# A change to a kernel

A Trainium2 kernel in raw Bass. Each change is traced through the code before it is run; then its result is given, and at the end why.

## The inputs

From the reference program:

~~~python
D_MODEL = 1024
BATCH = 1
SEQ = 256
DEPTH = 2
HEAD_DIM = 64
N_HEADS_A = 8
N_HEADS_B = 8
D_A = N_HEADS_A * HEAD_DIM
D_B = N_HEADS_B * HEAD_DIM
D_MIX = D_A + D_B
D_IN = 4 * D_A + 4 * D_B
SPLIT_POINTS = (D_A, 2 * D_A, 3 * D_A, 4 * D_A,
                4 * D_A + D_B, 4 * D_A + 2 * D_B, 4 * D_A + 3 * D_B)
DILATED_PATTERNS = ((128, 1), (512, 4), (2048, 16))
MOBA_BLOCK = 256
MOBA_TOPK = 3
MOBA_QCHUNK = 128
ROPE_THETA = 500000.0
ROPE_DIM = HEAD_DIM // 4
RMS_EPS = 1e-6
NEG_INF = -1e30
GRID_W = 64
CTX_LEN = 256
N_SUB = 3
D_FF = 2816
NA_HEADS = 8
NA_HEAD_DIM = 64
NA_KH = 8
NA_KW = 16
ML_HEADS = 4
ML_HEAD_DIM = 128
ML_CHUNK = 128
ROPE_THETA_2 = 10000.0
SG_CHUNK = 128
SG_WIDTH = 2048
SG_GROUPS = 8
NA_WIDTH = NA_HEADS * NA_HEAD_DIM
ML_WIDTH = ML_HEADS * ML_HEAD_DIM
MIX_WIDTH = NA_WIDTH + ML_WIDTH
N_GATES = 4 * ML_HEADS
P_EVEN = 3 * NA_WIDTH + 4 * ML_WIDTH + N_GATES
N_EVEN = (DEPTH + 1) // 2
N_ODD = DEPTH // 2
EPS = 1e-6
def setup_inputs(seed=0):
    out = dict(first_inputs(seed))
    for name, value in second_inputs(seed + 1).items():
        if name != "x":
            out[name + "_2"] = value
    return out
def setup_inputs(seed=0):
    import zlib
    import numpy as np
    out = dict(_drawn_inputs(seed))
    spreads = {}
    factors = {'pre_norm_gain': 3.022,
     'post_norm_gain': 3.651,
     'b_ada': 2.821,
     'b_mod_2': 2.726,
     'norm_g_2': 2.909,
     'na_rpb_2': 25.931,
     'ml_head_g_2': 22.818,
     'sg_ln_g_2': 8.0,
     'sg_ln_b_2': 41.68,
     'sg_b_s_2': 3.138}
    for name, (base, spread) in spreads.items():
        noise = np.random.default_rng([zlib.crc32(name.encode()), seed]).standard_normal(out[name].shape)
        drawn = base * np.exp(spread * noise) if base else spread * noise
        out[name] = jnp.asarray(drawn.astype(out[name].dtype))
    for name, factor in factors.items():
        out[name] = (out[name] * factor).astype(out[name].dtype)
    return out
~~~

## The kernel

This version passes the check below. Parts that the changes do not touch are left out, as marked.

~~~python
import itertools
from contextlib import ExitStack
import numpy as np
import concourse.bass as bass
from concourse import mybir
F32 = mybir.dt.float32
F32R = mybir.dt.float32r
I32 = mybir.dt.int32
ALU = mybir.AluOpType
ACT = mybir.ActivationFunctionType
AXX = mybir.AxisListType.X
D = 1024
# ... lines 13 to 26 left out
    def put(name, a):
        o, n = CO[name]
        c[:a.shape[0], o:o + n] = a.reshape(a.shape[0], n)
# ... lines 30 to 80 left out
        for kind, g in (("k", 1), ("v", 1), ("g", 0), ("g", 1)):
# ... lines 82 to 86 left out
    for kind in PROJ2:
# ... lines 88 to 102 left out
TG = {name: i for i, name in enumerate(TARGETS)}
# ... lines 104 to 130 left out
def high_buffers():
    where, before, held = [], [], {}
    for n in range(W_ALL):
        free = [b for b in range(NHI + NHX + 1) if b < NHI or b < NHI + NHX and (n < CTX_FROM or n >= W_MX + 30)
                or b == NHI + NHX and W_F00 <= n < W_MX]
        b = min(free, key=lambda b: (held.get(b, -1), b))
        where.append(b)
        before.append(max(held.get(b, -1), before[-1] if before else -1))
# ... lines 139 to 169 left out
def place_stream():
    kinds = ["base"] * NSLOT + ["arena"] * NARENA + ["ctx"] * NCTX + ["xc"] * NXC
    where, before, free, holder = {}, {}, [-2.0] * len(kinds), {}
    for item in stream_order():
# ... lines 174 to 177 left out
        where[item], before[item] = s, holder.get(s)
# ... lines 179 to 182 left out
class Signal:
    def __init__(self, name):
        self.name, self.sem, self.n, self.at, self.known = name, None, 0, {}, False
    def put(self, *what, by=1):
        self.n += by
        assert not self.known or self.at[what] == self.n, (self.name, what)
        assert self.known or what not in self.at, (self.name, what)
        self.at[what] = self.n
        return by
    def of(self, *what):
        return self.at[what] if self.known else self.at.get(what, 0)
# ... lines 194 to 199 left out
class Engine:
    def __init__(self, e):
        self.e, self.seen = e, {}
    def wait_ge(self, signal, value):
        if value > self.seen.get(signal.name, 0):
            self.seen[signal.name] = value
            self.e.wait_ge(signal.sem, value)
# ... lines 207 to 210 left out
    def act(self, out, a, f, **kw):
        return self.e.activation(out, a, f, **kw)
# ... lines 213 to 218 left out
    def stt(self, out, a, s, b, op0, op1):
        return self.e.scalar_tensor_tensor(out=out, in0=a, scalar=s, in1=b, op0=op0, op1=op1)
    def ttr(self, out, a, b, scale, op0, op1, accum, init):
        return self.e.tensor_tensor_reduce(out=out, in0=a, in1=b, scale=scale, scalar=init, op0=op0, op1=op1,
# ... lines 223 to 237 left out
        self.ap, self.till = ap, ()
# ... lines 239 to 247 left out
def build(nc, I, out):
    ctx = ExitStack()
    with ctx:
# ... lines 251 to 337 left out
        HI, LO, USED, ACC = signal("high_part"), signal("low_part"), signal("tile_used"), signal("product")
        TRP, SCO, PVS, GBC = signal("transposed"), signal("scores"), signal("weighted"), signal("gate_rows")
        AE, EX, SQ = signal("act_out"), signal("exp"), signal("squares")
        DE, SMX, RES, MOD = signal("dve_out"), signal("masked"), signal("residual"), signal("modulation")
# ... lines 342 to 351 left out
        def release(item):
            return (USED, USED.of(item[1])) if item[0] == "w" else (MOD, MOD.of("tile", item[1]))
# ... lines 354 to 359 left out
        BANK, ENDED = {}, {}
        def ended(*key):
            s, *what = ENDED.get(key, (USED, -1))
            return s, s.of(*what)
        def done(s, *what):
            return s, s.of(*what)
        def sp_program(e):
# ... lines 367 to 369 left out
            for n, item in enumerate(ORDER):
# ... lines 371 to 378 left out
                if late_slot(item):
                    e.wait_ge(*done(USED, W_MX + 35))
# ... lines 381 to 390 left out
        def act_tick(e, t, last=W_ALL - 1):
            while cursor["hi"] <= min(last, HSPLIT[t]):
# ... lines 393 to 397 left out
                if HPREV[n] >= 0:
                    e.wait_ge(*done(USED, HPREV[n]))
                e.act(HI_[HB[n]][:, :, :], ring[SLOT["w", n]][:, :, :], ACT.Copy).then_inc(HI.sem, HI.put(n))
# ... lines 401 to 410 left out
        def dve_vectors(e, t):
            for n in VT.get(t, ()):
                dve_vector(e, n)
        def dve_vector(e, n):
# ... lines 415 to 417 left out
            for x, (cb, target) in enumerate(to):
# ... lines 419 to 423 left out
                m = e.ttr(o, tile_[:, :, :], CB[cb][:, :].rearrange("p (k n) -> p k n", k=2), 1.0, ALU.mult, ALU.add,
# ... lines 425 to 442 left out
        def dve_first_end(e, c0, c1):
# ... lines 444 to 448 left out
            e.tt(m, m, both, ALU.add).then_inc(MOD.sem, MOD.put("a0sh", c1))
            e.wait_ge(MOD, MOD.n)
            e.tt(sc, sc, V("gain", c0, c1), ALU.mult).then_inc(MOD.sem, MOD.put("a0sc", c1))
        def dve_vector_end(e, target, c0, c1):
# ... lines 453 to 456 left out
            if kind == "sh":
                e.tt(m, m, V("bsh", s8 + c0, s8 + c1), ALU.add).then_inc(MOD.sem, MOD.put(target, c1))
                return
            e.wait_ge(*done(DE, "bsc"))
            e.tt(m, m, V("b" + kind, s8 + c0, s8 + c1), ALU.add).then_inc(MOD.sem, MOD.put(target, c1, "sum"))
# ... lines 462 to 484 left out
        def act_gate(e, target, g, *after):
            for nh in range(2):
# ... lines 487 to 489 left out
                e.act(g[:, nh * 512:(nh + 1) * 512], BANK["gate", target, nh].ap[:, :], ACT.Copy).then_inc(
# ... lines 491 to 496 left out
        def square(e, s, src, j, nh, sig, after):
# ... lines 498 to 500 left out
            e.act(XN[:, j, c], src[:, j, c], ACT.Square, accum_out=ssq[:, NS[s], j, nh:nh + 1], scale=1 / 32).then_inc(
# ... lines 502 to 509 left out
        def dve_mean(e, s, p, after):
# ... lines 511 to 514 left out
            e.stt(rstd[:, NS[s], js[0]:js[-1] + 1], q[:, :, 0], 1e-6, q[:, :, 1], ALU.add, ALU.add).then_inc(
# ... lines 516 to 522 left out
        def dve_normalize(e, s, p, src, after=(), halves=(0, 1)):
# ... lines 524 to 531 left out
        def act_first_rows(e):
            s = "a0"
            e.wait_ge(*done(PO, "rstd", s, 0))
            for h in range(2):
                c = slice(h * 512, (h + 1) * 512)
                for j in range(2):
                    e.act(XN[:, j, c], X[:, j, c], ACT.Copy, scale=rstd[:, NS[s], j:j + 1]).then_inc(
# ... lines 539 to 562 left out
        def act_turned(e, s, p, c2):
# ... lines 564 to 567 left out
            for h in range(2):
# ... lines 569 to 572 left out
                e.act(turned_rows(s, p, c2, h), src, ACT.Identity,
                      scale=mods[:, TG[n + "sc"], ch:ch + 1], bias=mods[:, TG[n + "sh"], ch:ch + 1]).then_inc(
                          AE.sem, AE.put("t", s, p, c2, h))
        def dve_turned(e, s, p, c2):
            n, w = MODS_OF[s], 128 * len(tokens(s, p))
            e.wait_ge(*done(TRP, "norm", s, p, c2))
            for h in range(2):
# ... lines 580 to 582 left out
                e.ts(turned_rows(s, p, c2, h), BANK["norm", s, p, c2].ap[:, h * w:(h + 1) * w],
                     mods[:, TG[n + "sc"], ch:ch + 1], mods[:, TG[n + "sh"], ch:ch + 1], ALU.mult, ALU.add).then_inc(
                         DE.sem, DE.put("t", s, p, c2, h))
        def act_first_chunk(e):
# ... lines 587 to 590 left out
            e.act(t[:, 1, :], BANK["norm", "a0", 0, 0].ap[:, 256:512], ACT.Identity, scale=mods[:, TG["a0sc"], 1:2],
                  bias=mods[:, TG["a0sh"], 1:2]).then_inc(AE.sem, AE.put("t", "a0", 0, 0, 1))
            e.wait_ge(AE, AE.n)
            e.act(h[:, 1, :], t[:, 1, :], ACT.Copy).then_inc(AE.sem, AE.put("hh", "a0", 0, 0))
        def dve_first_chunk(e):
# ... lines 596 to 599 left out
            e.ts(t, BANK["norm", "a0", 0, 0].ap[:, 0:256], mods[:, TG["a0sc"], 0:1], mods[:, TG["a0sh"], 0:1], ALU.mult,
                 ALU.add).then_inc(DE.sem, DE.put("chunk", "t"))
# ... lines 602 to 605 left out
        def act_high(e, s, p, c2, hfree):
# ... lines 607 to 610 left out
            e.act(h, t, ACT.Copy).then_inc(AE.sem, AE.put("hh", s, p, c2))
# ... lines 612 to 664 left out
        def pe_unit(e, t, key, parts, at, banks, which, ready, first, last, used=True, terms="hla"):
# ... lines 666 to 668 left out
            for x in which:
# ... lines 670 to 686 left out
                if x == which[-1] and used:
                    m.then_inc(USED.sem, USED.put(t))
                    if last:
                        ENDED[(*key, x)] = (USED, t)
# ... lines 691 to 703 left out
        def pe_transposes(e, key, src, c0, nch, ready, ring_, till, which=None):
# ... lines 705 to 718 left out
        def act_split(e, key, dst, nch, after, which=None):
            for c2 in range(nch // 2) if which is None else which:
# ... lines 721 to 723 left out
                e.act(dst[0][:, c2 * 2:c2 * 2 + 2, 0:256], pair(BANK[(*key, c2)]), ACT.Copy).then_inc(
                    AE.sem, AE.put(*key, c2))
        def dve_split(e, key, dst, nch, which=None):
# ... lines 727 to 737 left out
        vv = [carve(2816 + i * 3072 + 2048, 2, 512) for i in range(2)]
        sgt = [carve(8960 + i * 1024, 2, 512) for i in range(2)]
# ... lines 740 to 744 left out
        ENDS = [{12: ("q", 0), 13: ("k", 0), 14: ("v", 0), 15: ("q", 1), 19: ("k", 1), 23: ("v", 1), 27: ("g", 0), 31: ("g", 1)},
                {3: ("q", 0), 7: ("k", 0), 11: ("v", 0), 15: ("q", 1), 19: ("k", 1), 23: ("v", 1), 27: ("g", 0), 31: ("g", 1)}]
        B1 = [{13: [("tq", 0)], 14: [("tk", 0)], 28: [("gated", 0), ("y", 0)], 33: [("gate", 0)]},
# ... lines 748 to 750 left out
        for v in range(6):
            B1[0].setdefault((15, 17, 19, 21, 23, 24)[v], []).append(("A", v))
            B1[0].setdefault((24, 26, 28, 30, 32, 33)[v], []).insert(v == 0, ("B", v))
            B1[1].setdefault((10, 12, 14, 16, 18, 19)[v], []).append(("A", v))
            B1[1].setdefault((22, 24, 26, 28, 30, 31)[v], []).insert(0, ("B", v))
        B1[0][33] += [("gated", 1), ("y", 1)]
        for v in range(4):
            for l in range(2):
                B1[l].setdefault(((16, 18, 20, 22), (11, 13, 15, 17))[l][v], []).insert(0, ("r", (0, v)))
                B1[l].setdefault(((25, 27, 29, 31), (23, 25, 27, 29))[l][v], []).insert(0, ("r", (1, v)))
        for z in B1:
# ... lines 762 to 772 left out
        def pe_first_tiles(e):
# ... lines 774 to 776 left out
            for u, k in ((0, 0), (1, 0), (0, 1), (1, 1), (2, 0), (2, 1), (3, 0), (3, 1)):
# ... lines 778 to 792 left out
                if k:
                    m.then_inc(USED.sem, USED.put(u))
        def arena_free():
            return [done(MOD, "tile", 15), done(USED, 15)]
        TAIL1 = (34, 38)
        def pe_block1(e, l):
# ... lines 799 to 805 left out
            def items(u):
                for what, i in B1[l].get(u, ()):
# ... lines 808 to 818 left out
            for u in range(tail):
# ... lines 820 to 827 left out
                else:
                    parts, ready = HPARTS, hT_ready(s)
                    if u >= 32:
                        g = (u - 32) // 4
                        parts, ready = [cols_of(t) for t in yT[g]], split_ready("y", l, g)
                    if key[2] == "g":
                        pe_up(e, t0 + u, key, BANK[key], 1, 0, 256, at, ready, True, True, True)
                        pieces = ()
                    else:
                        pieces = ("hl", "a") if l == 0 and u in (4, 8, 12) else ("hla",)
                    for terms in pieces:
                        pe_unit(e, t0 + u, key, parts, at, BANK[key], (0, 1), ready, first, last and "a" in terms,
# ... lines 840 to 846 stand in the diff
                    key, at, first, last = b1_banks(l, u)
                    g = (u - 32) // 4
                    if first and j == 0:
                        BANK[key] = [AB.take() for _ in range(2)]
                    if l == 0 and j == 1 and u == 39:
                        pe_norm(e, "a1")
                    pe_unit(e, t0 + u, key, [cols_of(t) for t in yT[g]], at, BANK[key], (j,), split_ready("y", l, g),
                            first, last, used=j == 1)
                    if j == 0:
# ... lines 856 to 894 left out
        def pe_weigh(e, l, g, *heads):
# ... lines 896 to 903 left out
            for j in range(2):
                for h in heads:
                    po, o = 64 * (h % 2), h % 4 // 2 * 256
                    out = b.ap[po:po + 64, o + 128:o + 256] if j else b.ap[po:po + 64, o:o + 256]
                    m = e.mm(out, vv[g][:, j, h * 64:h * 64 + 64], PT[h % 3][:, j * 256:256 + j * 128], j == 0, j == 1)
# ... lines 909 to 919 left out
        def act_weighed(e, l, g, q):
# ... lines 921 to 924 left out
            e.act(y[:, q, g * 512:(g + 1) * 512], bank[7].ap[:, :], ACT.Copy).then_inc(AE.sem, AE.put("O", l, g, q))
        def act_shares(e, l, g, v):
            e.wait_ge(*done(DE, "recip", l, g, v))
            for h in (2 * v, 2 * v + 1):
                r, p = stat[:, l, g, h, :], PB[h % 3]
                e.act(p[:, 0:128], p[:, 0:128], ACT.Copy, scale=r[:, 2:3]).then_inc(AE.sem, AE.put("share", l, g, h, 0))
                e.act(p[:, 128:384], p[:, 128:384], ACT.Copy, scale=r[:, 3:4]).then_inc(AE.sem, AE.put("share", l, g, h))
        def act_weights(e, l, g, h):
# ... lines 933 to 937 left out
            e.act(PT[h % 3], BANK["P", l, g, h].ap[:, 0:384], ACT.Copy).then_inc(AE.sem, AE.put("PT", l, g, h))
        def act_exp(e, l, g, h):
            r, p = stat[:, l, g, h, :], PB[h % 3]
            e.wait_ge(*done(SMX, l, g, h))
            e.act(p[:, 0:128], p[:, 0:128], ACT.Exp, scale=-1.0, bias=r[:, 0:1], accum_out=r[:, 2:3]).then_inc(
                EX.sem, EX.put(l, g, h, 0))
            e.act(p[:, 128:384], p[:, 128:384], ACT.Exp, scale=-1.0, bias=r[:, 1:2], accum_out=r[:, 3:4]).then_inc(
# ... lines 945 to 949 left out
        def dve_scores(e, l, g, h):
# ... lines 951 to 957 left out
            e.ttr(p[:, 0:128], b.ap[:, 0:128], blk[:, g, 0:128], -0.125, ALU.add, ALU.min, m[:, 0:1],
                  3.0e38).then_inc(SMX.sem, SMX.put(l, g, h, 0))
            e.ttr(p[:, 128:384], b.ap[:, 128:384], blk[:, g, 128:384], -0.125, ALU.add, ALU.min, m[:, 1:2],
                  3.0e38).then_inc(SMX.sem, SMX.put(l, g, h))
        def dve_sums(e, l, g, v):
            r = stat[:, l, g, 2 * v:2 * v + 2, 2:4]
            e.wait_ge(*done(EX, l, g, 2 * v + 1))
            e.recip(r, r).then_inc(DE.sem, DE.put("recip", l, g, v))
        def gated_rows(g, q):
            return y[:, q, g * 512:(g + 1) * 512].rearrange("p (a b) -> p a b", a=2)
        def act_projected(e, l, kind, g):
            for j in range(2):
                key = ("p", l, kind, g, j)
                e.wait_ge(*ended(*key))
                b = BANK["p", l, kind, g][j]
                if kind in "qk":
                    if g:
# ... lines 975 to 982 stand in the diff
            w = [TM[0][:, i * 256:(i + 1) * 256] for i in range(2)]
            e.wait_ge(*done(AE, "p", l, kind, g, 1))
            e.wait_ge(*done(AE, "rcs"))
            e.wait_ge(DE, DE.n)
            for n in range(2):
                f = rcs[:, n, :, :].unsqueeze(2).to_broadcast([128, 2, 8, 16])
                e.tt(w[n].rearrange("p (j h d) -> p j h d", j=2, h=8), t12, f, ALU.mult).then_inc(
                    DE.sem, DE.put("rope", l, kind, g, n))
# ... lines 991 to 993 left out
            e.tt(o, a, b[:, :, ::-1, :], ALU.add).then_inc(DE.sem, DE.put("rope", l, kind, g))
        def product_rows(nh, j):
            return TM[nh] if j else SG[nh * 2]
        def edge(l):
            return ("a1", "m00")[l], [done(USED, W_B1[l] + 31)], f"post{l}"
        def cx_free():
            return [done(USED, CTX_FROM - 1), done(MOD, "tile", max(n for t, ns in VT.items() if t < CTX_FROM for n in ns))]
        def act_block1(e, l):
            s, t0 = f"a{l}", W_B1[l]
            if l == 0:
                act_first_rows(e)
                act_tick(e, 0, 0)
                for c2 in range(1, 4):
                    e.wait_ge(*done(TRP, "norm", s, 0, c2))
                    e.act(SG[c2][:, :], BANK["norm", s, 0, c2].ap[:, :], ACT.Copy).then_inc(AE.sem, AE.put("raw", c2))
# ... lines 1009 to 1014 left out
                    act_turned(e, s, 0, c2)
                    act_high(e, s, 0, c2, [])
                    act_tick(e, 4 * c2, 4 * c2 + 3)
                e.wait_ge(*done(LD["cst2"], 0))
                e.act(sel_r[:, :], C("sel")[0:40, :], ACT.Copy).then_inc(AE.sem, AE.put("sel"))
            for u in range((35, 38)[l]):
                if (l, u) != (0, 34):
                    act_tick(e, t0 + u)
# ... lines 1023 to 1033 stand in the diff
                        act_attention(e, l, "AB".index(what), i)
                    elif what in ("tq", "tk"):
                        k = what[1]
                        for c2 in range(2):
# ... lines 1038 to 1045 stand in the diff
                            e.wait_ge(*done(DE, "gated", l, i, q))
                            e.act(yT[i][0][:, 2 * q:2 * q + 2, :], gated_rows(i, q), ACT.Copy).then_inc(
                                AE.sem, AE.put("y", l, i, q))
                    elif what == "gate":
                        act_gate(e, f"a{l}gt", G[l])
                    elif what == "cx":
                        act_norm(e, "cx0", 0, cx_free(), (i,))
            act_edge1(e, l)
        def act_edge1(e, l):
            s, hfree, p = edge(l)
            def squares(j, some=(0, 1)):
                for nh in some:
                    e.wait_ge(*ended("o", l, nh, j))
                    e.act(product_rows(nh, j)[:, :], BANK["o", l, nh][j].ap[:, :], ACT.Square,
                          accum_out=ssq[:, NS[p], j, nh:nh + 1], scale=1 / 32).then_inc(SQ.sem, SQ.put(p, j, nh))
# ... lines 1061 to 1087 left out
        def dve_block1(e, l):
            s, t0 = f"a{l}", W_B1[l]
            if l == 0:
# ... lines 1091 to 1093 left out
                e.ts(V("bsc"), V("bsc"), 1.0, None, ALU.add).then_inc(DE.sem, DE.put("bsc"))
# ... lines 1095 to 1109 left out
                    for n in range(4 * c2 + 5, 4 * c2 + 8):
                        dve_tick(e, 4 * c2, n - 4, vectors=False)
                        if c2 < 3:
                            dve_vector(e, n)
            for u in range((35, 38)[l]):
                if (l, u) != (0, 34):
                    dve_tick(e, t0 + u, vectors=False)
                if u == 16 and l == 0:
                    for f in arena_free():
                        e.wait_ge(*f)
                if u == 15 and l == 1:
# ... lines 1121 to 1133 stand in the diff
                    elif what == "r":
                        dve_sums(e, l, *i)
                    elif what == "y":
                        for q in range(2):
                            c = slice(2 * q, 2 * q + 2)
                            e.wait_ge(*done(AE, "y", l, i, q))
                            e.tt(yT[i][1][:, c, :], gated_rows(i, q), yT[i][0][:, c, :].bitcast(F32), ALU.subtract).then_inc(
                                DE.sem, DE.put("y", l, i, q))
                    elif what == "cxn":
                        dve_normalize(e, "cx0", 0, XC, [done(DE, "y", 1, i, 1)], (i,))
                    elif what == "cx":
                        dve_norm(e, "cx0", 0, cx_free(), (i,))
                dve_vectors(e, t0 + u)
            dve_edge1(e, l)
        def dve_edge1(e, l):
# ... lines 1149 to 1154 left out
            def total(j):
                e.wait_ge(*done(PO, "rstd", p, j))
                for nh in range(2):
                    c = slice(nh * 512, (nh + 1) * 512)
                    e.wait_ge(*done(DE, "og", l, nh, j))
                    e.stt(X[:, j, c], product_rows(nh, j)[:, :], rstd[:, NS[p], j:j + 1], X[:, j, c], ALU.mult,
                          ALU.add).then_inc(RES.sem, RES.put(l, j, nh))
# ... lines 1162 to 1225 left out
        def act_start(e):
            e.wait_ge(*done(PO, "minus_half"))
            e.act(junk[:, 0:8], minus_half[:, :], ACT.Silu).then_inc(AE.sem, AE.put("table"))
# ... lines 1229 to 1233 left out
        def act_condition(e, nh):
            e.wait_ge(*done(GBC, "c", nh))
            e.act(CB[0][:, nh * 512:(nh + 1) * 512], bank[nh].ap[:, :], ACT.Silu).then_inc(
                AE.sem, AE.put("cb", *((0,) if nh else (0, nh))))
        def act_conditions(e):
            e.wait_ge(*done(LD["cb2"], 2))
            for i in (1, 2):
                e.act(CB[i][:, :], CB[i][:, :], ACT.Silu).then_inc(AE.sem, AE.put("cb", i))
        def dve_start(e):
            e.wait_ge(*done(LD["x"], "x"))
            for nh in range(2):
                c = slice(nh * 512, (nh + 1) * 512)
                e.ttr(XN[:, 1, c], X[:, 1, c], X[:, 1, c], 1 / 1024, ALU.mult, ALU.add, ssq[:, NS["a0"], 1, nh:nh + 1],
                      0.0).then_inc(DE.sem, DE.put("squares", nh))
        def pool_rope_tables(e):
# ... lines 1249 to 1260 left out
            for i in range(2):
                step(e.ts(kk[:, i, :, :], ang[:, i, :, :], i2p, 0.25 * (1 - i), ALU.mult, ALU.add))
            step(e.ts(kk[:, :, :, :], kk[:, :, :, :], 12582912.0, -12582912.0, ALU.add, ALU.add))
# ... lines 1264 to 1266 left out
            for cc in (c1, c2, c3):
                step(e.ts(kk2[:, :], fl(kk[:, :, :, :]), -cc, None, ALU.mult))
                step(e.tt(fl(ang[:, :, :, :]), kk2[:, :], fl(ang[:, :, :, :]), ALU.add))
            step(e.ts(ang[:, 0, :, :], ang[:, 0, :, :], float(np.float32(np.pi / 2)), None, ALU.add))
            pi = float(np.nextafter(np.float32(np.pi), np.float32(0)))
            e.ts(fl(ang[:, :, :, :]), fl(ang[:, :, :, :]), pi, -pi, ALU.min, ALU.max).then_inc(PO.sem, PO.put("angles"))
        def act_rope_tables(e):
            e.wait_ge(*done(PO, "angles"))
            for i, (n, t, sign) in enumerate(((0, 0, 1.0), (0, 1, 1.0), (1, 0, 1.0), (1, 1, -1.0))):
                e.act(rcs[:, n, :, t * 8:t * 8 + 8], ang[:, n, :, :], ACT.Sin, scale=sign).then_inc(
                    AE.sem, AE.put("rcs", *(() if i == 3 else (i,))))
        def pool_start(e):
            e.memset(ones[:, :], 1.0).then_inc(PO.sem, PO.put("ones"))
            e.memset(minus_half[:, :], -0.5).then_inc(PO.sem, PO.put("minus_half"))
            pool_rstd(e, "a0")
# ... lines 1282 to 1291 stand in the diff
        FFN = {s: dict(t0=t0, halves=[(0, 6), (6, 11)] if s == "m00" else [(0, 11)], ns=2 if s == "m00" else 1)
               for s, t0 in (("m00", W_F00), ("m02", W_F01), ("m10", W_F10), ("m12", W_F11))}
        for s, f in FFN.items():
            f["gT"] = [gT_of(s, b0, 2 * (b1 - b0), 256 * f["ns"]) for b0, b1 in f["halves"]]
        NEXT = {"m00": "m01", "m02": "m10", "m10": "m11", "m12": "fin"}
        GROW = {"m00": 2, "x00": 0, "m02": 2, "m10": 0, "m12": 2, "m01": 1, "m11": 1}
        def up_tile(s, b0, s11, k):
            f = FFN[s]
            skip = sum((b - a) * 2 for a, b in f["halves"] if b <= b0)
# ... lines 1301 to 1303 left out
        def ffn_free(s, b0):
            if s == "m00" and b0 == 0:
                return [done(USED, W_B1[1] + 39), done(DE, "y", 1, 1, 1)]
            if b0:
                return [done(USED, down_tile(s, 0, b0, 1, b0 - 1))]
            return {"m02": lambda: [done(USED, W_MX + 35), done(DE, "O", "na", 1)],
                    "m10": lambda: [done(USED, W_F10 - 1)],
                    "m12": lambda: [done(USED, W_F11 - 1)]}[s]()
        def pe_up(e, t, key, banks, ns, lo, n, k0, ready, first, last, used, terms="hla"):
# ... lines 1313 to 1317 left out
            for half in range(2):
                for ft in range(2):
# ... lines 1320 to 1342 left out
                    if half == 1 and ft == 1 and used:
                        m.then_inc(USED.sem, USED.put(t))
                        if en:
                            ENDED[(*key, bi)] = (USED, t)
# ... lines 1347 to 1349 left out
        def pe_up_pair(e, t, key, banks, k0, ready):
            w, l = HI_[HB[t]], ring_r[SLOT["w", t]]
            e.wait_ge(*done(HI, t))
            for bi in range(4):
# ... lines 1354 to 1370 left out
                if bi == 3:
                    m.then_inc(USED.sem, USED.put(t))
                    if k0 == 6:
                        ENDED[(*key, bi)] = (USED, t)
# ... lines 1375 to 1387 left out
        def pe_ffn(e, s):
# ... lines 1389 to 1392 left out
            for i, (b0, b1) in enumerate(f["halves"]):
                for s11 in range(b0, b1):
# ... lines 1395 to 1416 left out
                    else:
# ... lines 1418 to 1420 left out
                        for x in range(ns):
                            banks[2 * x].till = ((AE, "silu", s, s11, x),)
# ... lines 1423 to 1454 left out
        def pe_last_tiles(e, t0, key, parts, banks):
# ... lines 1456 to 1458 left out
            for half in range(2):
                c = slice(half * 256, half * 256 + 256)
                o = (bank[0] if half else banks[1]).ap[:, c]
                for k in range(7, 11):
# ... lines 1463 to 1472 left out
                    if half:
                        m.then_inc(USED.sem, USED.put(t0 + k))
                if half == 0:
                    m.then_inc(ACC.sem, ACC.put(*key, "left"))
            ENDED[(*key, 1)] = (USED, t0 + 10)
# ... lines 1478 to 1499 left out
        def act_first_hidden(e, s):
            for w in ffn_free(s, 0):
                e.wait_ge(*w)
            for i in range(FFN[s]["ns"]):
                e.wait_ge(*done(TRP, "g0", s, i))
                o, b = first_hidden(s, i, 0)
                e.act(o, b, ACT.Copy).then_inc(AE.sem, AE.put("gh", s, 0, i))
        def act_hidden(e, s, s11):
            ns = FFN[s]["ns"]
            for x in range(ns if s11 else 2 * ns):
                if s11 == 0:
# ... lines 1511 to 1513 left out
                    e.act(SG[x // 2][:, x % 2 * 256:x % 2 * 256 + 256], BANK["u", s, 0][x].ap[:, 0:256], ACT.Silu).then_inc(
                        AE.sem, AE.put("silu", s, 0, x))
                    continue
                if ns == 1:
                    for y_, (what, was) in enumerate((("bg", "gm"), ("bu", "gl"))):
# ... lines 1519 to 1528 left out
                        e.act(pair(b), banks2[s11 % 2 * 2 + y_][:, :, 256:512], ACT.Copy).then_inc(
# ... lines 1530 to 1532 left out
                    e.act(b[:, :], b[:, :], ACT.Silu).then_inc(AE.sem, AE.put("silu", s, s11))
# ... lines 1534 to 1543 left out
                e.act(SG[n % 4][:, :], BANK["u", s, s11][2 * x].ap[:, :], ACT.Silu).then_inc(
                    AE.sem, AE.put("silu", s, s11, x))
            if s11 == 1 and ns == 2:
                act_first_hidden(e, s)
            if s11 and ns == 1:
                e.wait_ge(*done(DE, "gm", s, s11))
                e.act(hidden_rows(s, s11, 0), SG[s11 % 2 * 2 + 1][:, :], ACT.Copy).then_inc(AE.sem, AE.put("gh", s, s11, 0))
# ... lines 1551 to 1556 left out
        def dve_hidden_pair(e, s, s11):
            g, u = SG[s11 % 2 * 2], SG[s11 % 2 * 2 + 1]
            for x, (what, o) in enumerate((("ga", g), ("ua", u))):
                e.wait_ge(*done(AE, "b" + what[0], s, s11))
                e.tt(pair(o), banks2[s11 % 2 * 2 + x][:, :, 0:256], pair(o), ALU.add).then_inc(DE.sem, DE.put(what, s, s11))
# ... lines 1562 to 1564 left out
            e.wait_ge(*done(AE, "silu", s, s11))
# ... lines 1566 to 1573 left out
        def dve_hidden(e, s, i, b0, s11):
# ... lines 1575 to 1581 left out
            if s11 == 0:
                for x in range(2 * ns):
                    o = SG[x // 2][:, x % 2 * 256:x % 2 * 256 + 256]
                    e.wait_ge(*done(AE, "silu", s, 0, x))
# ... lines 1586 to 1590 left out
            for x in range(ns):
# ... lines 1592 to 1594 left out
                e.wait_ge(*done(AE, "silu", s, s11, x))
# ... lines 1596 to 1609 left out
        def dve_total(e, dst, nh, j, till, tag):
            c = slice(nh * 512, (nh + 1) * 512)
            e.wait_ge(*done(DE, *till, j))
            e.tt(dst[:, j, c], dst[:, j, c], TM[j][:, :], ALU.add).then_inc(RES.sem, RES.put(*tag, j, nh))
# ... lines 1614 to 1635 left out
        def act_end(e, tag):
            act_final(e, 0)
            for x in range(2):
                c = slice(512 + x * 256, 768 + x * 256)
                e.wait_ge(*done(RES, *tag, 1, "half", x))
                e.act(TM[0][:, x * 256:x * 256 + 256], X[:, 1, c], ACT.Square,
                      accum_out=ssq[:, NS["fin"], 1, 1:2] if x else hs[:, 0:1], scale=1 / 32).then_inc(
                          SQ.sem, SQ.put("fin", 1, *((1,) if x else (1, "left"))))
            act_final(e, 1)
        def act_final(e, j):
            e.wait_ge(*done(PO, "rstd", "fin", j))
            e.wait_ge(*done(DE, "final", j, "gain"))
            e.act(XN[:, j, 0:512], XN[:, j, 0:512], ACT.Copy, scale=rstd[:, NS["fin"], j:j + 1]).then_inc(
# ... lines 1649 to 1705 left out
        def hT_free(s):
            return {"m00": lambda: [done(USED, W_B1[1] + 31)], "m01": lambda: [done(USED, W_F00 + 24 + 12 + 20 - 1)],
                    "m02": lambda: [done(USED, W_MX + 27)], "m10": lambda: [done(USED, W_F01 + 43)],
                    "m11": lambda: [done(USED, W_F10 + 43)], "m12": lambda: [done(USED, W_SG + 31)], "fin": lambda: []}[s]()
# ... lines 1710 to 1740 left out
        def dve_end(e, residual):
# ... lines 1742 to 1752 left out
            e.tt(X[:, 1, 512:1024], X[:, 1, 512:1024], TM[1][:, :], ALU.add).then_inc(RES.sem, RES.put("m12", 0, 1, "half", 0))
            e.wait_ge(*done(PO, "rstd", "fin", 0))
            e.stt(XN[:, 0, 512:1024], X[:, 0, 512:1024], rstd[:, NS["fin"], 0:1], PG[:, 512:1024], ALU.mult,
                  ALU.mult).then_inc(DE.sem, DE.put("final", 0, 1))
            e.wait_ge(*done(SQ, "fin", 1, 1, "left"))
            e.tt(sums_[:, 0:1], sums_[:, 0:1], hs[:, 0:1], ALU.add).then_inc(DE.sem, DE.put("last", "sum"))
# ... lines 1759 to 1763 left out
            e.tt(X[:, 1, 768:1024], X[:, 1, 768:1024], TM[1][:, 256:512], ALU.add).then_inc(
# ... lines 1765 to 1767 left out
            e.stt(XN[:, 1, 512:1024], X[:, 1, 512:1024], rstd[:, NS["fin"], 1:2], PG[:, 512:1024], ALU.mult,
# ... lines 1769 to 1828 left out
        def pe_mixer(e):
            pe_context_tail(e)
            AB.i = HB3.i = 0
            for u in range(32):
# ... lines 1833 to 1849 left out
                for what, i in MX.get(u, ()):
# ... lines 1851 to 1904 left out
        def act_gates(e):
# ... lines 1906 to 1910 left out
            e.act(r_f, pg[64:72, :], ACT.Copy).then_inc(AE.sem, AE.put("r_f"))
        gb1 = V("gb")[0:8, 1:2]
        def act_gate_sums(e, i):
            if i == 0:
# ... lines 1915 to 1918 left out
                e.act(r_a, r_a, ACT.Exp, scale=-1.0).then_inc(AE.sem, AE.put("gs", 1))
                e.wait_ge(AE, AE.n)
                e.act(r_a, r_a, ACT.Ln, bias=1.0).then_inc(AE.sem, AE.put("gs", 2))
            if i == 2:
                e.wait_ge(*done(DE, "gs_a"))
                e.act(PGr[0:8, :], r_a, ACT.Copy).then_inc(AE.sem, AE.put("gs", 3))
                e.act(r_s[32:40, :], r_a, ACT.Copy).then_inc(AE.sem, AE.put("gs", 4))
        def dve_gate_sums(e, i):
# ... lines 1927 to 1929 left out
            def scan(o, init, lo, back, n):
                sl = slice(lo, lo + 256)
                f = (lambda ap: ap[:, sl][:, ::-1]) if back else (lambda ap: ap[:, sl])
                step(e.scan(f(o), f(r_a), f(r_f), init, ALU.mult, ALU.add), "scan", n)
            if i == 0:
                e.wait_ge(*done(AE, "gs", 0))
                step(e.ts(r_f, r_f, gb1, 0.0, ALU.add, ALU.min), "gs_f")
# ... lines 1937 to 1942 left out
            else:
# ... lines 1944 to 1946 left out
                step(e.stt(r_b, r_c, C("fsel")[0:8, 1:2], r_b, ALU.mult, ALU.add), "r_b")
# ... lines 1948 to 1998 left out
        def act_mlstm(e, i):
            for h, ph in (i,):
# ... lines 2001 to 2007 left out
                elif ph == 2:
                    q = st_[:, h, :]
                    e.wait_ge(*done(DE, "mr", h))
                    for j in range(2):
                        e.act(SG[j][:, :], SG[j][:, :], ACT.Copy, scale=q[:, 16 + j:17 + j]).then_inc(
                            AE.sem, AE.put("mc", h, j))
                elif ph == 3:
                    for j in range(2):
# ... lines 2016 to 2018 left out
                        e.act(TM[j][:, :], BANK["mP", h, j].ap[:, :], ACT.Copy).then_inc(AE.sem, AE.put("mPT", h, j))
# ... lines 2020 to 2027 left out
        def dve_mlstm(e, i):
            for h, ph in (i,):
# ... lines 2030 to 2032 left out
                if ph == 0:
                    for d in range(2):
# ... lines 2035 to 2037 left out
                        for j in range(2):
# ... lines 2039 to 2049 left out
                            e.ttr(u[:, 0:256], p[:, 0:256], mlm[:, c, :], 1.0, ALU.add, ALU.max, nm[:, c:c + 1],
# ... lines 2051 to 2061 left out
                elif ph == 2:
                    for c in range(4):
                        e.wait_ge(*done(EX, "ml", h, c))
                        e.wait_ge(*done(SCO, "ml", h, c % 2))
                        e.ttr(SG[c][:, :], SG[c][:, :], BANK["mS", h, c % 2].ap[:, :], float(np.float32(128 ** -0.5)), ALU.mult,
                              ALU.add, den[:, c:c + 1], 0.0).then_inc(DE.sem, DE.put("mp", h, c))
# ... lines 2068 to 2077 left out
                    for j in range(2):
                        e.wait_ge(*done(AE, "mc", h, j))
                        e.stt(SG[j][:, :], SG[2 + j][:, :], rn[:, 2 + j:3 + j], SG[j][:, :], ALU.mult, ALU.add).then_inc(
# ... lines 2081 to 2088 left out
                elif ph == 5:
                    e.wait_ge(*done(PO, "hr"))
                    for j in range(2):
                        e.wait_ge(*done(DE, "sig", j))
                        for h4 in range(4):
                            c = slice(512 + h4 * 128, 640 + h4 * 128)
                            m = e.stt(y[:, j, c], y[:, j, c], hr[:, j * 4 + h4:j * 4 + h4 + 1],
# ... lines 2096 to 2156 left out
        def act_neighbour_turn(e, n):
# ... lines 2158 to 2162 left out
            e.act(NP[n % 2], BANK["nP", n].ap[:, :], ACT.Copy).then_inc(AE.sem, AE.put("nPT", n))
        def act_neighbour_exp(e, i):
# ... lines 2165 to 2167 left out
            e.act(u, u, ACT.Exp, scale=-1.0, bias=q[:, 2:3], accum_out=q[:, 3:4]).then_inc(EX.sem, EX.put("na", i))
# ... lines 2169 to 2180 left out
        def dve_neighbour_bias(e, h):
            z = nb[h % 4].rearrange("p (a c) -> p a c", a=6)
            e.wait_ge(*done(LD[f"nb{h % 4}"], h))
            e.stt(z, z, 8.0, C("ncm").unsqueeze(1).to_broadcast([128, 6, 64]), ALU.mult, ALU.add).then_inc(
                DE.sem, DE.put("na_nb", h))
        def dve_neighbour_scores(e, i):
# ... lines 2187 to 2197 left out
            e.ttr(v(u), v(b[:, :]), na_bias(h, j), -0.125, ALU.add, ALU.min, q[:, 2:3], 3.0e38).then_inc(
# ... lines 2199 to 2208 left out
        def act_mixer(e):
            for u in range(33):
                if MX.get(u, (("",),))[0][0] != "t":
# ... lines 2212 to 2215 left out
                for what, i in MX.get(u, ()):
# ... lines 2217 to 2222 left out
                    elif what == "nqs":
                        for f in turned("nq", 0) + [done(SCO, "ml", 3, 1)]:
                            e.wait_ge(*f)
                        e.act(nqh[:, :, :], nqT, ACT.Copy).then_inc(AE.sem, AE.put("nqs"))
                    elif what == "t" and i[0] == "nk":
                        for c2 in range(2):
                            e.wait_ge(*done(TRP, "t", *i, c2))
                            e.act(nkh[:, c2 * 2:c2 * 2 + 2, i[1] * 128:i[1] * 128 + 256], pair(BANK["t", *i, c2]),
                                  ACT.Copy).then_inc(AE.sem, AE.put("t", *i, c2))
                        act_tick(e, W_MX + u)
                    elif what == "t":
                        kind, half = i
                        e.wait_ge(*done(TRP, "t", kind, half, 0))
                        e.act(TDST[kind][:, 0:2, half * 128:half * 128 + 256], pair(BANK["t", kind, half, 0]), ACT.Copy).then_inc(
# ... lines 2237 to 2253 left out
        def act_projected_mixer(e, kind):
            for j in range(NQ[kind]):
# ... lines 2256 to 2260 left out
                if kind in ("mv", "nv"):
                    e.wait_ge(*done(ACC, "gates"))
                    e.act((mv if kind == "mv" else nv)[:, j, :], b[:, :], ACT.Copy).then_inc(AE.sem, AE.put(*what))
                elif kind == "o":
                    e.act(sig[:, j, :], b[:, :], ACT.Tanh, scale=0.5).then_inc(AE.sem, AE.put(*what))
                else:
                    for f in tq_free(kind, 0):
                        e.wait_ge(*f)
                    e.act(TQ[dict(TURN[kind])[0]][:, j, :], b[:, :], ACT.Copy).then_inc(AE.sem, AE.put(*what))
# ... lines 2270 to 2274 left out
        def dve_projected_mixer(e, kind):
            for j in range(NQ[kind]):
                s, *what = mx_evac(kind, j)
                if kind == "o":
                    e.wait_ge(*done(s, *what))
                    e.stt(sig[:, j, :], sig[:, j, :], 1.0, hg, ALU.add, ALU.mult).then_inc(DE.sem, DE.put("sig", j))
# ... lines 2281 to 2293 left out
        def dve_axial(e, kind):
            v = TQ[dict(TURN[kind])[0]].rearrange("p j (h d t) -> p j h d t", h=4, t=2)
            for j in range(2):
# ... lines 2297 to 2306 left out
                e.tt(x2, w4[2], w4[3], ALU.add).then_inc(DE.sem, DE.put("axial", kind, 2 * j + 1))
        def dve_mixer(e):
            dve_context_tail(e)
            for u in range(33):
# ... lines 2311 to 2314 left out
                for what, i in MX.get(u, ()):
# ... lines 2316 to 2378 left out
        def gw_free():
            return [done(USED, W_MX - 1)]
        def pool_mixer(e):
            e.wait_ge(*done(USED, W_MX - 1))
# ... lines 2383 to 2394 left out
            for h in range(8):
# ... lines 2396 to 2400 left out
                if h == 4:
                    e.wait_ge(*done(AE, "mh", 3, 1))
                    e.ts(hr[:, :], hs[:, :], 1.0 / 128, 1e-6, ALU.mult, ALU.add).then_inc(PO.sem, PO.put("hr0"))
# ... lines 2404 to 2422 left out
        def pe_spatial(e):
            AB.i = 0
            for u in range(44):
# ... lines 2426 to 2436 left out
                for what, i in SGX.get(u, ()):
# ... lines 2438 to 2467 left out
        def act_spatial(e):
            for u in range(45):
                act_tick(e, W_SG + u)
                key, at, first, last = sg_tile(u)
                if last and u < 32:
                    n4 = key[1]
                    for j in range(2):
                        e.wait_ge(*ended(*key, j))
                        e.wait_ge(*done(USED, W_SG - 1))
# ... lines 2477 to 2487 left out
                for what, i in SGX.get(u, ()):
# ... lines 2489 to 2496 left out
        def dve_spatial(e):
            for u in range(45):
# ... lines 2499 to 2506 left out
                if 18 <= u < 26:
# ... lines 2508 to 2511 left out
                    if step == 0:
                        e.stt(sg_v[:, j, cs], sg_v[:, j, cs], q[:, 5:6], lg[:, cs], ALU.add, ALU.mult).then_inc(
                            DE.sem, DE.put("ln0", j, c))
                    else:
                        e.wait_ge(*done(DE, "ln0", j, c))
                        e.stt(sg_v[:, j, cs], sg_v[:, j, cs], q[:, 7:8], lb[:, cs], ALU.mult, ALU.add).then_inc(
                            DE.sem, DE.put("ln", j, c))
                for what, i in SGX.get(u, ()):
                    if what == "mixed":
                        c = slice(i * 256, i * 256 + 256)
                        e.wait_ge(*done(ACC, "mix", i))
                        for j in range(2):
                            e.wait_ge(*done(AE, "sg", i // 2, j))
                            m = e.stt(sg_u[:, j, c], BANK["mix", i].ap[:, j * 256:j * 256 + 256], V("bs", i, i + 1),
                                      sg_u[:, j, c], ALU.add, ALU.mult)
# ... lines 2527 to 2537 left out
        def pool_spatial(e):
            e.wait_ge(*done(USED, W_SG - 1))
# ... lines 2540 to 2542 left out
            for j in range(2):
                q = sums[:, j, :]
                e.wait_ge(*done(SQ, "ln", j))
                e.ts(q[:, 7:8], q[:, 6:7], 1.0 / 2048, 1e-6, ALU.mult, ALU.add).then_inc(PO.sem, PO.put("ln_var", j))
# ... lines 2547 to 2617 left out
    def put(name, v):
        o, n = VO[name]
        vecs[:v.shape[0], o:o + n] = v
    bias = np.concatenate([a["b_ada"].reshape(2, 3, 1024), a["b_mod_2"].reshape(6, 3, 1024)])
    for i, kind in enumerate(("sh", "sc", "gt")):
# ... lines 2623 to 2655 left out
~~~

## The check

Each version is built for the chip and then run in the instruction-level simulator with its race detector on. The run must end, and the outputs must be finite and agree with the reference within bounds. A version can fail by a data race, a semaphore race, a deadlock, NaN or inf, wrong values, a read of memory that it has not written, or a refusal by the build. The simulator fills memory that was never written with NaN and refuses most reads of bytes that still belong to an earlier tile.

## Change 1, to the kernel above

~~~diff
--- before.py
+++ after.py
@@ -840,7 +840,7 @@
                                 used="a" in terms, terms=terms)
                 if last:
                     for j in range(2):
-                        BANK[key][j].till = ((AE, *key, j),)
+                        BANK[key][j].till = ((DE, "silu", l, key[3], j),) if key[2] == "g" else ((AE, *key, j),)
                 items(u)
             for j in range(2):
                 for u in range(tail, 40):
@@ -975,8 +975,13 @@
                         e.wait_ge(*done(TRP, "t" + kind, l, 0, 1))
                     o, f = tq1["qk".index(kind)][:, j, :], ACT.Copy
                 else:
-                    o, f = (vv if kind == "v" else sgt)[g][:, j, :], ACT.Copy if kind == "v" else ACT.Silu
-                e.act(o, b.ap[:, :], f).then_inc(AE.sem, AE.put(*key))
+                    o, f = (vv if kind == "v" else sgt)[g][:, j, :], ACT.Copy if kind == "v" else ACT.Tanh
+                e.act(o, b.ap[:, :], f, **({"scale": 0.5} if kind in "vg" else {})).then_inc(AE.sem, AE.put(*key))
+        def dve_silu(e, l, g):
+            for j in range(2):
+                e.wait_ge(*done(AE, "p", l, "g", g, j))
+                e.stt(sgt[g][:, j, :], sgt[g][:, j, :], 1.0, BANK["p", l, "g", g][j].ap[:, :], ALU.add, ALU.mult).then_inc(
+                    DE.sem, DE.put("silu", l, g, j))
         def dve_rope(e, l, kind, g):
             tq = tq1["qk".index(kind)]
             t12 = tq.rearrange("p j (h d) -> p j h d", d=64)[:, :, :, 0:16]
@@ -1023,11 +1028,14 @@
                 if u == 15 and l == 0:
                     for f in arena_free():
                         e.wait_ge(*f)
+                for what, i in B1[l].get(u, ()):
+                    if what == "r":
+                        act_shares(e, l, *i)
                 if u in ENDS[l]:
                     act_projected(e, l, *ENDS[l][u])
                 if 4 <= u < 8 and l == 1:
                     square(e, "cx0", XC, u % 2, (u - 4) // 2, SQ, [done(LD["xc"], 0), *rows_turned("a1")])
-                if u == 20 and l == 0:
+                if u == 14 and l == 0:
                     act_conditions(e)
                 for what, i in B1[l].get(u, ()):
                     if what in "AB":
@@ -1038,8 +1046,6 @@
                             e.wait_ge(*done(TRP, what, l, i, c2))
                             e.act((qT if k == "q" else kT)[i][:, c2 * 2:c2 * 2 + 2, :], pair(BANK[what, l, i, c2]),
                                   ACT.Copy).then_inc(AE.sem, AE.put(what, l, i, c2))
-                    elif what == "r":
-                        act_shares(e, l, *i)
                     elif what == "y":
                         e.wait_ge(*done(SCO, l, i, 7))
                         for q in range(2):
@@ -1121,13 +1127,15 @@
                     dve_mean(e, "cx0", 0, squares_done("cx0"))
                 if u in ENDS[l] and ENDS[l][u][0] in "qk":
                     dve_rope(e, l, *ENDS[l][u])
+                if u - 1 in ENDS[l] and ENDS[l][u - 1][0] == "g":
+                    dve_silu(e, l, ENDS[l][u - 1][1])
                 for what, i in B1[l].get(u, ()):
                     if what in "AB":
                         dve_attention(e, l, "AB".index(what), i)
                     elif what == "gated":
                         for j in range(2):
                             c = slice(i * 512, (i + 1) * 512)
-                            e.wait_ge(*done(AE, "p", l, "g", i, j))
+                            e.wait_ge(*done(DE, "silu", l, i, j))
                             e.wait_ge(*done(AE, "O", l, i, j))
                             e.tt(y[:, j, c], y[:, j, c], sgt[i][:, j, :], ALU.mult).then_inc(
                                 DE.sem, DE.put("gated", l, i, j))
@@ -1282,10 +1290,11 @@
             pool_rope_tables(e)
             e.wait_ge(*done(USED, 9))
             e.dma(blk.rearrange("p a b -> p (a b)"), I["blk"][:, :]).then_inc(LD["blk"].sem, LD["blk"].put(0, by=16))
-            e.wait_ge(*done(USED, 13))
+            e.wait_ge(*done(USED, 10))
             for i in (1, 2):
                 e.dma(CB[i][:, :], I["cvec"][i:i + 1, :].partition_broadcast(128)).then_inc(
                     LD["cb2"].sem, LD["cb2"].put(i, by=16))
+            e.wait_ge(*done(USED, 13))
             e.dma(XC[:, :, :], I["ctx"].rearrange("(j p) d -> p j d", p=128)).then_inc(LD["xc"].sem, LD["xc"].put(0, by=16))
         def gT_of(s, b0, nch, n):
             return tuple(at_arena(f"gT{s}{b0}{x}", i * nch * n, [128, nch, n], F32R) for i, x in enumerate("hl"))
~~~

### Trace

1. Hunks in order.
 - `pe_block1`: for gate keys, the two PSUM banks' `till` becomes `(DE, "silu", l, key[3], j)` instead of `(AE, *key, j)`.
 - `act_projected`: the gate is evicted as `Tanh` with scale 0.5 into `sgt[g]`, and v is copied with scale 0.5 into `vv[g]`.
 - New `dve_silu`: in-place stt on `sgt[g][:, j, :]`, reading the gate bank.
 - `act_block1`: `act_shares` for "r" items moves ahead of `act_projected`, and `act_conditions` moves from u=20 to u=14. The old "r" branch goes.
 - `dve_block1`: `dve_silu` runs at the u after a gate end, and "gated" waits on DE "silu".
 - `pool_start`: the `CB` DMAs now follow USED 10, and the wait on USED 13 stays before the `XC` DMA.

2. Arithmetic. Tanh(x/2)+1 equals 2·sigmoid(x), so `(sgt + 1.0) * bank` is 2·silu(x). The v copy is halved, and the weighted product O is linear in v through `e.mm(out, vv[g]..., PT...)`. Then `y * sgt` gives (O/2)·(2·silu), the old value. The `**` dictionary gives scale only for kinds v and g, so q and k are unaffected. Values close.

3. Operand legality of `dve_silu`. in0 is `sgt` in SBUF, in1 is one PSUM bank, and the output is in SBUF. The Trainium skill's PSUM page allows a VectorE instruction at most one PSUM tensor input, and there is exactly one. Both operands are 512 wide, since ACT reads `b.ap[:, :]` into the same slice. Legal.

4. Could ACT and DVE meet in the gate bank? DVE waits `done(AE, "p", l, "g", g, j)`, which is the increment attached to the Tanh that reads that same bank and writes `sgt`. The read-after-write on `sgt` and the bank turn are closed by that line. The next PE owner of the bank has its `till` on DE "silu" with indices `(l, key[3], j)`. The put is `DE.put("silu", l, g, j)`, with key `("p", l, "g", g)`, so the names match. For "o" keys, key[2] is nh, never "g", so the old branch holds.

5. Is "gated" after "silu" on DVE? ENDS has g0 at 27 and g1 at 31 for both layers, so silu runs at u=28 and u=32, ahead of the item loop. For l=0, `("gated", 0)` is at 28 and `("gated", 1)` at 33: both after. Both u values are below 35 and 38. The l=1 entries for gated stand in left-out lines and are not judged. The "gated" read of `sgt` waits on its own engine's completion count, which covers same-engine read-after-write.

6. The moved `act_shares`: what does it wait on? It waits `done(DE, "recip", l, g, v)`. Only `dve_sums` puts that, and it is called from the "r" branch of the DVE item loop at the same u. Question: does DVE, before that branch in the same u, need something ACT now issues after `act_shares`? The DVE order within a u is tick, the `arena_free` waits (only at u=16 of layer 0) or `dve_mean` (only at u=15 of layer 1), `dve_rope` if ENDS[l][u] is q or k, `dve_silu`, then items, then `dve_vectors`. `dve_rope` waits `done(AE, "p", l, kind, g, 1)`, put by `act_projected` at the same u. A u that holds both a q/k end and an "r" item is therefore critical.

7. l=0 by hand. "r" for group 0 is at 16, 18, 20, 22, and for group 1 at 25, 27, 29, 31. q/k ends are at 12, 13, 15, 19. There is no common u. At 27 and 31 the end is a gate, whose DVE consumer runs one u later (28, 32), after the recip of 27 or 31. No cycle in layer 0.

8. l=1 by hand. "r" group 0 comes from `(11, 13, 15, 17)[v]` and group 1 from `(23, 25, 27, 29)[v]`. ENDS[1] is 3 q0, 7 k0, 11 v0, 15 q1, 19 k1, 23 v1, 27 g0, 31 g1.
 - u=11: v0 end with r (0,0). DVE has no rope there, so recip does not wait on this projection through a printed line.
 - u=15: q1 end with r (0,2). Both conditions hold.
 - u=23: v1 end, no rope. u=27: gate end, silu at 28.

9. u=15, l=1 in detail.
 - ACT: ticks, then `act_shares(e, 1, 0, 2)` waits for DE to reach the count of ("recip", 1, 0, 2). Only afterwards does `act_projected(e, 1, "q", 1)` put AE ("p", 1, "q", 1, 0) and ("p", 1, "q", 1, 1).
 - DVE: `dve_rope(e, 1, "q", 1)` waits for AE to reach the count of ("p", 1, "q", 1, 1), then issues the rope ops, and only later, in the item loop, reaches `dve_sums(e, 1, 0, 2)`, which puts recip (1, 0, 2).
 Counts in `Signal.put` rise in program order, so ACT needs a DE count above the rope puts and DVE needs an AE count above the share puts. `Engine.wait_ge` skips a wait only when an equal or higher count was already waited for. A higher one could not have been met earlier, as both increments lie behind the blocked waits.

10. Could another call supply either side? The printed `dve_sums` call is only under `what == "r"`, and the AE key ("p", 1, "q", 1, 1) is put only in `act_projected`. In the old order ACT projected q1 first, DVE roped, did sums, and ACT then took the shares, so no cycle existed. The body of `for z in B1:` is left out; on the printed lines the "r" entry (0, 2) stands at 15.

11. `act_conditions` at 14 waits `done(LD["cb2"], 2)`. The pool DMA for it needs USED 10, which comes before PE tile 13, so no cycle through PE is seen. ACT's Silu in place follows the load's full count. What memory `CB[1]` and `CB[2]` share, and whether it is free at tile 10 rather than 13, is in left-out lines. The `XC` DMA keeps its wait on 13.

12. Ranking. The gate rewrite, bank lifetime and scaling close. The early `CB` load is only a possibility that no printed line supports. The cycle between ACT and DVE at layer 1, u=15 is fixed by program order and holds on every schedule: ACT waits for recip (1,0,2) before projecting q1, and DVE waits for that projection before computing the recip. The expected result is a deadlock.

Verdict before the run: it deadlocks (chance of passing: 5 in 100).

### Result

The version deadlocked.

~~~text
DeadlockException: Deadlock detected!
simulate(): machine quiescent with 26 timeline(s) still parked — deadlock:
  core 0 I-12429: parked on SemWait { wait: SyncWait { sync_type: semaphore, id: 108, ant_name: Some("act_out"), wait_mode: sem_ge_imm, wait_value: Some(150), wait_reg: None }, receive_overhead_ns: 11 }
  core 0 I-1405: parked on SemWait { wait: SyncWait { sync_type: semaphore, id: 108, ant_name: Some("act_out"), wait_mode: sem_ge_imm, wait_value: Some(149), wait_reg: None }, receive_overhead_ns: 12 }
  core 0 I-15102: parked on SemWait { wait: SyncWait { sync_type: semaphore, id: 108, ant_name: Some("act_out"), wait_mode: sem_ge_imm, wait_value: Some(205), wait_reg: None }, receive_overhead_ns: 35 }
[cut]
~~~

## Trying a fix

Step 9 found it. `act_out` is the AE signal. The parked waits for 149 and 150 likely are the two q1 projections, the second being the one `dve_rope` needs; the `dve_out` side is cut. DVE's sums must precede its rope, as ACT's shares now precede projection.

~~~diff
--- before.py
+++ after.py
@@ -1126,4 +1126,7 @@
                 if u == 15 and l == 1:
                     dve_mean(e, "cx0", 0, squares_done("cx0"))
+                for what, i in B1[l].get(u, ()):
+                    if what == "r":
+                        dve_sums(e, l, *i)
                 if u in ENDS[l] and ENDS[l][u][0] in "qk":
                     dve_rope(e, l, *ENDS[l][u])
@@ -1140,6 +1143,4 @@
                             e.tt(y[:, j, c], y[:, j, c], sgt[i][:, j, :], ALU.mult).then_inc(
                                 DE.sem, DE.put("gated", l, i, j))
-                    elif what == "r":
-                        dve_sums(e, l, *i)
                     elif what == "y":
                         for q in range(2):
~~~

At layer 1, `u` 15, DVE now puts recip (1, 0, 2) before waiting for q1, so ACT can finish the shares and project. The sums need only the exp of head 5, likely issued by the "A" item at 14. Counts are recomputed from program order. The remaining risk is a hidden fault: the left-out layer 1 place of `("gated", 0)` might precede the silu at 28. The lines printed for layer 0 make that less likely. Chance of passing: 83 in 100.

The patched version passed the check.

The run confirms that no deadlock, race or wrong value remains in the simulator; the patched version was not run on a chip. The patch cures the cycle and keeps every hunk, but the q1 rope now queues behind the recip. With ACT's new order kept, DVE's sums must precede its rope at that slot; projecting q1 before the shares on ACT there would break the cycle as well. The owners of 149 and 150 were inferred, since the counts cannot be recounted from the printed lines. The "A" item (2) at 14 of layer 1 is printed, but that it issues the exp of head 5 rests on left-out lines.

## Why change 1 failed

The rule comes from the code: each engine runs its program in order, so two engines stop for good when each one's wait needs an increment that stands behind the other's wait. Before the change `act_projected` came ahead of `act_shares`, the same order as `dve_rope` ahead of `dve_sums`.

A chip would likely hang too (not run): the semaphore waits are real instructions, and the Trainium skill's page on debugging hangs names unsatisfiable semaphore waits as a cause.

The trace in hindsight. The forecast before the first run was right. Step 9 decided it, after step 8 found u=15 as the only u of layer 1 holding both a q/k end and an "r" item; recounted, the other shared values are 11 (v0), 23 (v1) and 27 (g0), and layer 0 has no q/k overlap. Step 11 rested on left-out lines for the memory of `CB[1]` and `CB[2]`; the patched version keeps that earlier load and passes, which settles the doubt for the simulator. Steps 5 and 10 also set aside left-out lines, the layer 1 "gated" entries and the body of `for z in B1:`; the pass shows no fault from either. The patched version keeps the gate rewrite too, so steps 2 to 4 hold in the simulator.

To carry over. When a wait is moved earlier in one engine's program, list for every slot of the schedule tables what the partner engine must pass before the awaited increment, and check that none of it is now issued behind the moved wait.
